# A change to a kernel

A Trainium2 kernel in Tile. Each change is traced through the code before it is run; then its result is given, and at the end why.

## The inputs

From the reference program:

~~~python
D_MODEL = 1024
BATCH = 1
SEQ = 1024
DEPTH = 1
CHUNK = 64
Q_BLOCK = 128
PLE_DIM = 256
ROPE_THETA = 10000.0
DA_HEADS = 4
DA_QK_DIM = 64
DA_V_DIM = 128
DA_QK_W = DA_HEADS * 2 * DA_QK_DIM
DA_V_W = DA_HEADS * DA_V_DIM
ML_HEADS = 4
ML_DIM = 128
ML_W = ML_HEADS * ML_DIM
ML_CONV = 4
D_FF = 2816
FF_CONV = 3
EPS = 1e-6
IN_SIZES = (DA_QK_W, DA_QK_W, DA_V_W, 2 * ML_W, ML_W, ML_W, 2 * ML_HEADS, D_MODEL, D_MODEL)
N_IN = DA_QK_W * 2 + DA_V_W + 2 * ML_W + ML_W + ML_W + 2 * ML_HEADS + 2 * D_MODEL
kernel_name = "diffattn_mlstm_gated_hybrid_block"
_first_inputs = setup_inputs
_narrow_inputs = setup_inputs
~~~

The reference program's inputs, by name, type and shape:

~~~text
x: float32 [1, 1024, 1024]
p: float32 [1, 1, 1024, 256]
norm1_g: float32 [1, 1024]
w_in: float32 [1, 1024, 5640]
b_if: float32 [1, 8]
conv_m_w: float32 [1, 4, 1024]
lam_q1: float32 [1, 64]
lam_k1: float32 [1, 64]
lam_q2: float32 [1, 64]
lam_k2: float32 [1, 64]
da_norm_g: float32 [1, 128]
ml_norm_g: float32 [1, 128]
w_ya: float32 [1, 512, 1024]
w_yb: float32 [1, 512, 1024]
w_o: float32 [1, 1024, 1024]
norm2_g: float32 [1, 1024]
w_up: float32 [1, 1024, 5632]
conv_f_w: float32 [1, 3, 2816]
conv_f_b: float32 [1, 2816]
w_down: float32 [1, 2816, 1024]
w_ple: float32 [1, 256, 1024]
w_pg: float32 [1, 1024, 1024]
final_g: float32 [1024]
~~~

## The kernel

This version passes the check below. Parts that the changes do not touch are left out, as marked.

~~~python
import math
from contextlib import ExitStack
import numpy as np
import concourse.bass as bass
import concourse.tile as tile
from concourse import mybir
from concourse._compat import with_exitstack
F32 = mybir.dt.float32
F32R = mybir.dt.float32r
AF = mybir.ActivationFunctionType
ALU = mybir.AluOpType
AX = mybir.AxisListType
PSUM = bass.MemoryType.PSUM
DRAM = bass.MemoryType.DRAM
P = 128
D = 1024
S = 1024
HALF = 512
KD = D // P
NTB = S // P
H = 4
CHUNK = 64
PLE = 256
D_FF = 2816
NFF = D_FF // P
# ... lines 26 to 28 left out
NEG = -3.0e38
MASKED = -1.0e30
T_Q, T_K, T_VA, T_QM, T_KM, T_VM, T_OM, T_GA, T_GB = 0, 4, 8, 12, 16, 20, 24, 28, 36
_VEC_COLS = {}
_vec_n = 0
for _name, _w in (
    ("g1", KD), ("g2", KD), ("gf", KD),
    ("cm", 8 * 4), ("cf", NFF * 3), ("cb", NFF),
    ("gda", 1), ("gml", 1), ("bi", 1), ("bf", 1),
):
    _VEC_COLS[_name] = (_vec_n, _vec_n + _w)
    _vec_n += _w
N_VEC = _vec_n
@with_exitstack
def block_kernel(ctx: ExitStack, tc: tile.TileContext, a: dict, out: bass.AP):
    nc = tc.nc
    PE, ACT, DVE, POOL, SP = nc.tensor, nc.scalar, nc.vector, nc.gpsimd, nc.sync
    cst = ctx.enter_context(tc.tile_pool(name="cst", bufs=1))
    wp = ctx.enter_context(tc.tile_pool(name="wp", bufs=3))
# ... lines 48 to 59 stand in the diff
    ident = cst.tile([P, P], F32, tag="ident", name="ident")
    SP.dma_start(out=ident, in_=a["ident"])
    ones = cst.tile([P, P], F32, tag="ones", name="ones")
    DVE.memset(ones, 1.0)
    mhalf = cst.tile([P, NTB], F32, tag="mhalf", name="mhalf")
    DVE.memset(mhalf, -0.5)
# ... lines 66 to 75 stand in the diff
            (lo_eng or DVE).tensor_tensor(out=lo, in0=src, in1=hi.bitcast(F32), op=ALU.subtract)
        else:
            ACT.activation(out=hi, in_=src, func=AF.Copy, scale=scale)
            DVE.scalar_tensor_tensor(
                out=lo, in0=src, scalar=scale, in1=hi.bitcast(F32), op0=ALU.mult, op1=ALU.subtract)
    def load_w(dram, nk, cols=P, lo_eng=None):
        pieces = []
        k0 = 0
        while k0 < nk:
            n = min(4, nk - k0)
            wf = wp.tile([P, 4, P], F32, tag="wf", name="wf")
            wh = wp.tile([P, 4, P], F32R, tag="wh", name="wh")
            wl = wp.tile([P, 4, P], F32R, tag="wl", name="wl")
            SP.dma_start(out=wf[:, :n, :cols], in_=dram[:, k0:k0 + n, :])
            split(wh[:, :n, :cols], wl[:, :n, :cols], wf[:, :n, :cols], lo_eng=lo_eng or POOL)
            for k in range(n):
# ... lines 92 to 110 stand in the diff
        for i, tb in enumerate(tbs):
            PE.matmul(pcol[:, i:i + 1], ss[:, i * P:(i + 1) * P], ones[:, 0:1], start=True, stop=True)
        ms = cst.tile([P, NTB], F32, tag="rms_ms", name="ms")
        DVE.tensor_scalar(out=ms[:, :n], in0=pcol[:, :n], scalar1=1.0 / D, scalar2=EPS, op0=ALU.mult, op1=ALU.add)
        POOL.tensor_tensor(out=dst[:, tbs[0]:tbs[0] + n], in0=ms[:, :n], in1=mhalf[:, :n], op=ALU.pow)
    def rms_bcast(cols, tbs, dst, name):
        for q in range(0, len(tbs), 4):
            pbc = mid(f"pbc_{name}")
            for i, tb in enumerate(tbs[q:q + 4]):
                dg = cst.tile([P, P], F32, tag="rms_dg", name="dg", bufs=2)
                DVE.tensor_scalar(out=dg, in0=ident, scalar1=cols[:, tb:tb + 1], scalar2=None, op0=ALU.mult)
                PE.matmul(pbc[:, i * P:(i + 1) * P], ones, dg, start=True, stop=True)
            n = len(tbs[q:q + 4])
            ACT.activation(out=dst[:, q * P:(q + n) * P], in_=pbc[:, :n * P], func=AF.Copy)
    def sumsq(ss, src, first, pool, n=S):
        if first:
            ACT.activation(out=ss, in_=src, func=AF.Square)
        else:
            sq = pool.tile([P, n], F32, tag="sq", name="sq")
            ACT.activation(out=sq, in_=src, func=AF.Square)
            POOL.tensor_tensor(out=ss, in0=ss, in1=sq, op=ALU.add)
    ALL_TB = list(range(NTB))
    rstd = cst.tile([P, S], F32, tag="rstd", name="rstd1")
    rcol = cst.tile([P, NTB], F32, tag="rcol", name="rcol")
    first = {t: load_w(a["w_in"][t], KD, lo_eng=DVE) for t in (T_Q,)}
    xg = []
    with tc.tile_pool(name="ld", bufs=3) as ld:
        ss = ld.tile([P, S], F32, tag="ss", name="ss1", bufs=1)
        for k in range(KD):
            xt = ld.tile([P, S], F32, tag="xt", name="xt", bufs=6)
            SP.dma_start(out=xt, in_=a["xT"][k * P:(k + 1) * P, :])
            hi = xp.tile([P, S], F32R, tag="X", name="xh")
            lo = xp.tile([P, S], F32R, tag="X", name="xl")
            DVE.tensor_scalar(out=hi, in0=xt, scalar1=v("g1", k), scalar2=None, op0=ALU.mult)
            DVE.scalar_tensor_tensor(out=lo, in0=xt, scalar=v("g1", k), in1=hi.bitcast(F32),
                                     op0=ALU.mult, op1=ALU.subtract)
            sumsq(ss, xt, k == 0, ld)
# ... lines 148 to 201 stand in the diff
        PE.transpose(pr[0:32, P:2 * P], gcf[:, 32:64], ident)
        ig, fx = rows[0], rows[1]
        DVE.tensor_scalar(out=ig, in0=pr[0:32, 0:P], scalar1=v("bi")[0:32], scalar2=None, op0=ALU.add)
        DVE.tensor_scalar(out=fx, in0=pr[0:32, P:2 * P], scalar1=v("bf")[0:32], scalar2=None, op0=ALU.add)
        y, z, z2, pz = rows[2:6]
        DVE.scalar_tensor_tensor(out=y, in0=fx, scalar=-1.0, in1=fx, op0=ALU.mult, op1=ALU.max)
        ACT.activation(out=y, in_=y, func=AF.Exp, scale=-1.0)
        DVE.tensor_scalar(out=z, in0=y, scalar1=2.0, scalar2=None, op0=ALU.add)
        DVE.reciprocal(out=z, in_=z)
        DVE.tensor_tensor(out=z, in0=z, in1=y, op=ALU.mult)
        DVE.tensor_tensor(out=z2, in0=z, in1=z, op=ALU.mult)
        DVE.tensor_scalar(out=pz, in0=z2, scalar1=1.0 / 15.0, scalar2=None, op0=ALU.mult)
        for d in (13, 11, 9, 7, 5, 3):
            DVE.scalar_tensor_tensor(out=pz, in0=pz, scalar=1.0 / d, in1=z2, op0=ALU.add, op1=ALU.mult)
        DVE.scalar_tensor_tensor(out=pz, in0=pz, scalar=1.0, in1=z, op0=ALU.add, op1=ALU.mult)
        DVE.tensor_scalar(out=fx, in0=fx, scalar1=0.0, scalar2=None, op0=ALU.min)
        DVE.scalar_tensor_tensor(out=fx, in0=pz, scalar=-2.0, in1=fx, op0=ALU.mult, op1=ALU.add)
        b, u, ml = rows[2], rows[0], rows[3]
        DVE.tensor_tensor_scan(out=b, data0=ones[0:32, :], data1=fx, initial=0.0, op0=ALU.mult, op1=ALU.add)
        DVE.tensor_tensor(out=u, in0=ig, in1=b, op=ALU.subtract)
        DVE.tensor_tensor_scan(out=ml, data0=u, data1=u, initial=NEG, op0=ALU.max, op1=ALU.max)
# ... lines 223 to 231 stand in the diff
                out=mp[:, h * 8 + 1:h * 8 + 8], data0=el[:, h * 8:h * 8 + 7],
# ... lines 233 to 239 stand in the diff
        DVE.tensor_tensor(out=bm, in0=b, in1=nm_, op=ALU.subtract)
        ACT.activation(out=wi, in_=nm_, func=AF.Exp, bias=mpc)
        ACT.activation(out=em, in_=bm, func=AF.Exp, scale=-1.0)
        ACT.activation(out=wk, in_=u, func=AF.Exp, bias=nm_[:, P - 1:P])
        SP.dma_start(out=bc_d[0], in_=nm_)
        SP.dma_start(out=bc_d[1], in_=wi)
        pt = mid("pt")
        for i, r in enumerate((u, wk, em)):
            PE.transpose(pt[:, i * 32:(i + 1) * 32], r, ident[0:32, 0:32])
        ACT.activation(out=mg.rearrange("p a b -> p (a b)"), in_=pt[:, 0:96], func=AF.Copy)
# ... lines 250 to 256 stand in the diff
        SP.dma_start(out=sc_, in_=a["lam"].partition_broadcast(P))
        tab_c = at.tile([P, S], F32, tag="tabc", name="tab_c")
        tab_s = at.tile([P, S], F32, tag="tabs", name="tab_s")
        SP.dma_start(out=tab_c, in_=a["rope_c"])
        SP.dma_start(out=tab_s, in_=a["rope_s"])
        lp = at.tile([P, 2, 64], F32, tag="oh", name="lp", bufs=2)
        lr = at.tile([P, 2], F32, tag="lr", name="lr")
        lv = sc_.rearrange("p (m two d) -> p m two d", m=2, two=2)
        DVE.tensor_tensor(out=lp, in0=lv[:, :, 0, :], in1=lv[:, :, 1, :], op=ALU.mult)
        DVE.tensor_reduce(out=lr, in_=lp, axis=AX.X, op=ALU.add)
        ACT.activation(out=lr, in_=lr, func=AF.Exp)
# ... lines 268 to 340 stand in the diff
                    pt = mid("pt")
                    for j in range(j0, j1):
                        PE.transpose(pt[:, (j - j0) * P:(j - j0 + 1) * P], es[0][:, j * P:(j + 1) * P], ident)
                    ACT.activation(out=wT[:, j0 * P:j1 * P], in_=pt[:, :(j1 - j0) * P], func=AF.Copy)
                pav = mid("pav")
                for j in range(qb + 1):
                    PE.matmul(pav[:, :P], wT[:, j * P:(j + 1) * P], va[:, j, :], start=(j == 0), stop=(j == qb))
                oh = at.tile([P, P], F32, tag="oh", name="oh", bufs=2)
                DVE.tensor_scalar(out=oh, in0=pav[:, :P], scalar1=rr[:, 0:1], scalar2=None, op0=ALU.mult)
                s2 = at.tile([P, 1], F32, tag="s2", name="s2", bufs=3)
                osq = at.tile([P, P], F32, tag="osq", name="osq", bufs=2)
                ACT.activation(out=osq, in_=oh, func=AF.Square, accum_out=s2)
                DVE.tensor_scalar(out=s2, in0=s2, scalar1=1.0 / P, scalar2=EPS, op0=ALU.mult, op1=ALU.add)
                rn = at.tile([P, 1], F32, tag="rn", name="rn", bufs=3)
                POOL.tensor_tensor(out=rn, in0=s2, in1=mhalf[:, 0:1], op=ALU.pow)
# ... lines 356 to 366 stand in the diff
    yp = yp_ctx.enter_context(tc.tile_pool(name="yp", bufs=16))
    ao_hl = []
    for h in range(H):
        hi = yp.tile([P, S], F32R, tag="y", name="aoh")
        lo = yp.tile([P, S], F32R, tag="y", name="aol")
        split(hi, lo, aos[h])
        ao_hl.append((hi, lo))
# ... lines 374 to 410 stand in the diff
            dec = mw.tile([P, NTB], F32, tag="dec", name="dec", bufs=2)
            DVE.tensor_copy(out=dec, in_=wb.rearrange("p (c t) -> p c t", c=NTB)[:, :, P - 1])
            POOL.tensor_tensor(out=wb, in0=wb, in1=qT, op=ALU.mult)
            xb = work("xb")
            SP.dma_start(out=xb, in_=bc_d[0, g, :].rearrange("c t -> (c t)").partition_broadcast(P))
            xv = xb.rearrange("p (c t) -> p c t", c=NTB)
            POOL.tensor_tensor(out=xv, in0=xv, in1=mask.unsqueeze(1).to_broadcast([P, NTB, P]), op=ALU.add)
# ... lines 418 to 439 stand in the diff
                cs = slice(c * P, (c + 1) * P)
                pn = mid("pn")
                PE.matmul(pn[:, :P + 1], xb[:, cs], v1[:, c, :], start=True, stop=(c == 0))
                if c:
                    PE.matmul(pn[:, :P + 1], wb[:, cs], C, start=False, stop=True)
                ACT.activation(out=num[:, c, :], in_=pn[:, :P + 1], func=AF.Copy)
# ... lines 446 to 452 stand in the diff
                        DVE.scalar_tensor_tensor(out=Cn, in0=C, scalar=dec[:, c:c + 1], in1=pc[:, :P + 1],
                                                 op0=ALU.mult, op1=ALU.add)
                    C = Cn
            def col(name):
                return mw.tile([P, NTB], F32, tag=name, name=name, bufs=2)
            rd, mu, var = col("rd"), col("mu"), col("var")
            DVE.scalar_tensor_tensor(out=rd, in0=num[:, :, P], scalar=-1.0, in1=num[:, :, P], op0=ALU.mult, op1=ALU.max)
            DVE.tensor_tensor(out=rd, in0=rd, in1=mg[:, 2, g], op=ALU.max)
            DVE.reciprocal(out=rd, in_=rd)
            DVE.tensor_reduce(out=mu, in_=num[:, :, 0:P], axis=AX.X, op=ALU.add)
            DVE.tensor_scalar(out=mu, in0=mu, scalar1=-1.0 / P, scalar2=None, op0=ALU.mult)
            DVE.tensor_tensor(out=num[:, :, 0:P], in0=num[:, :, 0:P],
# ... lines 465 to 523 stand in the diff
        for h in range(KD):
            SP.dma_start(out=a["dbg"][h], in_=ya[h])
    xr = ctx.enter_context(tc.tile_pool(name="xr", bufs=8))
    hp = ctx.enter_context(tc.tile_pool(name="hp", bufs=16))
    x1, h2 = [], []
    with tc.tile_pool(name="n2", bufs=2) as n2:
        ss = n2.tile([P, S], F32, tag="ss", name="ss2", bufs=1)
# ... lines 531 to 544 stand in the diff
        rms_bcast(rcol, ALL_TB, rstd, "n2")
    with tc.tile_pool(name="ff", bufs=2) as ff:
        f0 = 0
# ... lines 548 to 580 stand in the diff
        hi = hp.tile([P, S], F32R, tag="h", name="x2h")
        lo = hp.tile([P, S], F32R, tag="h", name="x2l")
        split(hi, lo, x1[j])
        x2.append((hi, lo))
    with tc.tile_pool(name="fin", bufs=2) as fp:
        for k in range(PLE // P):
            t = xp.tile([P, S], F32, tag="X", name="pf")
            SP.dma_start(out=t, in_=a["pT"][k * P:(k + 1) * P, :])
            hi = xp.tile([P, S], F32R, tag="X", name="ph")
            lo = xp.tile([P, S], F32R, tag="X", name="pl")
            split(hi, lo, t)
            ph.append((hi, lo))
        for half in range(2):
            hs = slice(half * HALF, (half + 1) * HALF)
            tbs = ALL_TB[half * 4:half * 4 + 4]
            ss = fp.tile([P, HALF], F32, tag="ss", name="ss3", bufs=1)
# ... lines 597 to 609 stand in the diff
            rb = fp.tile([P, HALF], F32, tag="rb", name="rb")
            rms_bcast(rcol, tbs, rb, f"n3{half}")
            for j in range(KD):
                DVE.scalar_tensor_tensor(out=x1[j][:, hs], in0=x1[j][:, hs], scalar=v("gf", j), in1=rb,
                                         op0=ALU.mult, op1=ALU.mult)
                SP.dma_start(out=out[j * P:(j + 1) * P, hs], in_=x1[j][:, hs])
    ps_ctx.close()
def _tiles(w, order=None):
    k, n = w.shape
# ... lines 619 to 621 left out
def _layout(inp):
    f = {k: np.asarray(x) for k, x in inp.items()}
# ... lines 624 to 630 left out
    def put(name, arr):
        lo, hi = _VEC_COLS[name]
# ... lines 633 to 643 left out
    s_ = np.arange(P)
# ... lines 645 to 655 left out
        "w_ya": _tiles(f["w_ya"][0]),
        "w_yb": _tiles(f["w_yb"][0]),
        "w_o": _tiles(f["w_o"][0]),
        "w_up": _tiles(f["w_up"][0]),
        "w_down": _tiles(f["w_down"][0]),
# ... lines 661 to 677 left out
~~~

## The check

Each version is built for the chip and then run in the instruction-level simulator with its race detector on. The run must end, and the outputs must be finite and agree with the reference within bounds. A version can fail by a data race, a semaphore race, a deadlock, NaN or inf, wrong values, a read of memory that it has not written, or a refusal by the build. The simulator fills memory that was never written with NaN and refuses most reads of bytes that still belong to an earlier tile. Tile gives a tile its slot at its first write; tiles of one tag take their slots in the order in which the code first writes them, while other ready work may be reordered; a deadlock over slots is found when the kernel is built.

## Change 1, to the kernel above

~~~diff
--- before.py
+++ after.py
@@ -48,12 +48,11 @@
     xp = ctx.enter_context(tc.tile_pool(name="xp", bufs=16))
     ps_ctx = ExitStack()
     pools = {}
-    def psum_phase(tag, nbig, nmid):
+    def psum_phase(tag, **bufs):
         ps_ctx.close()
-        pools["big"] = ps_ctx.enter_context(tc.tile_pool(name=f"pb{tag}", bufs=nbig, space=PSUM))
-        if nmid:
-            pools["mid"] = ps_ctx.enter_context(tc.tile_pool(name=f"pm{tag}", bufs=nmid, space=PSUM))
-    psum_phase("a", 3, 2)
+        for kind, n in bufs.items():
+            pools[kind] = ps_ctx.enter_context(tc.tile_pool(name=f"ps_{kind}_{tag}", bufs=n, space=PSUM))
+    psum_phase("a", acc=2, mid=2, big=2)
     drp = ctx.enter_context(tc.tile_pool(name="drp", bufs=1, space=DRAM))
     vec = cst.tile([P, N_VEC], F32, tag="vec", name="vec")
     SP.dma_start(out=vec, in_=a["vecs"])
@@ -66,10 +65,14 @@
     def v(name, i=0, n=1):
         lo = _VEC_COLS[name][0] + i
         return vec[:, lo:lo + n]
+    def acc(name):
+        return pools["acc"].tile([P, HALF], F32, tag="acc", name=name)
+    def mid(name):
+        return pools["mid"].tile([P, HALF], F32, tag="mid", name=name)
     def big(name):
         return pools["big"].tile([P, S], F32, tag="big", name=name)
-    def mid(name):
-        return pools["mid"].tile([P, HALF], F32, tag="mid", name=name)
+    def half_slice(half):
+        return slice(half * HALF, (half + 1) * HALF)
     def split(hi, lo, src, scale=None, lo_eng=None):
         if scale is None:
             ACT.activation(out=hi, in_=src, func=AF.Copy)
@@ -92,19 +95,20 @@
                 pieces.append((wh[:, k, :cols], wl[:, k, :cols]))
             k0 += n
         return pieces
-    def gemm(ps, w, rhs, halves=(0, 1)):
-        for half in halves:
-            gemm_to(ps, half, w, rhs, half)
-    def gemm_to(ps, dst_half, w, rhs, half):
+    def gemm_half(w, rhs, half, name):
         n = len(w)
-        o = ps[:, dst_half * HALF:(dst_half + 1) * HALF]
-        c = slice(half * HALF, (half + 1) * HALF)
+        ps = acc(name)
+        c = half_slice(half)
         for k in range(n):
             wh, wl = w[k]
             xh, xl = rhs[k]
-            PE.matmul(o, wh, xh[:, c], start=(k == 0), stop=False)
-            PE.matmul(o, wh, xl[:, c], start=False, stop=False)
-            PE.matmul(o, wl, xh[:, c], start=False, stop=(k == n - 1))
+            PE.matmul(ps, wh, xh[:, c], start=(k == 0), stop=False)
+            PE.matmul(ps, wh, xl[:, c], start=False, stop=False)
+            PE.matmul(ps, wl, xh[:, c], start=False, stop=(k == n - 1))
+        return ps
+    def gemm(w, rhs, name, evict):
+        for half in range(2):
+            evict(half, half_slice(half), gemm_half(w, rhs, half, name))
     def rms_cols(ss, dst, tbs, name):
         pcol = mid(f"pcol_{name}")
         n = len(tbs)
@@ -148,54 +152,52 @@
             xg.append((hi, lo))
         rms_cols(ss, rcol, ALL_TB, "n1")
         rms_bcast(rcol, ALL_TB, rstd, "n1")
-    def z_tile(t, name):
+    def z_tile(t, name, evict):
         w = first.pop(t, None) or load_w(a["w_in"][t], KD)
-        ps = big(name)
-        gemm(ps, w, xg)
-        return ps
-    def tok_tile(t, tmp_pool, tmp_tag, tmp_bufs, pool, tag, width, name, bufs):
-        ps = z_tile(t, f"ps_{name}")
-        fm = tmp_pool.tile([P, S], F32, tag=tmp_tag, name="fm", bufs=tmp_bufs)
-        DVE.tensor_tensor(out=fm, in0=ps, in1=rstd, op=ALU.mult)
+        gemm(w, xg, name, evict)
+    def tok_tile(t, tmp, pool, tag, width, name, bufs):
         tk = pool.tile([P, NTB, width], F32, tag=tag, name=name, bufs=bufs)
-        for q in range(2):
+        def evict(half, c, ps):
+            fm = tmp()
+            DVE.tensor_tensor(out=fm[:, c], in0=ps, in1=rstd[:, c], op=ALU.mult)
             pt = mid("pt")
             for i in range(4):
-                tb = q * 4 + i
-                PE.transpose(pt[:, i * P:(i + 1) * P], fm[:, tb * P:(tb + 1) * P], ident)
+                PE.transpose(pt[:, i * P:(i + 1) * P], fm[:, (half * 4 + i) * P:(half * 4 + i + 1) * P], ident)
             ACT.activation(
-                out=tk[:, q * 4:(q + 1) * 4, 0:P],
+                out=tk[:, half * 4:half * 4 + 4, 0:P],
                 in_=pt.rearrange("p (a b) -> p a b", a=4), func=AF.Copy)
+        z_tile(t, f"ps_{name}", evict)
         return tk
     mg = cst.tile([P, 3, 32], F32, tag="mg", name="mg")
     bc_d = drp.tile([2, 32, P], F32, tag="bc_d", name="bc_d")
-    def mlstm_gates(gp, at):
-        wgf = gp.tile([P, KD, 8], F32, tag="wgf", name="wgf")
+    def mlstm_gates(at):
+        wgf = at.tile([P, KD, 8], F32, tag="oh", name="wgf", bufs=2)
         SP.dma_start(out=wgf, in_=a["w_g"])
-        wg = at.tile([P, S], F32R, tag="qk", name="wg", bufs=7)
+        wg = at.tile([P, S], F32R, tag="qk", name="wg", bufs=NQK)
         POOL.memset(wg.bitcast(F32), 0.0)
         wg = wg.rearrange("p (k c) -> p k c", k=KD)
         split(wg[:, :, 0:8], wg[:, :, 8:16], wgf)
-        pgt = big("pg")
+        g16 = at.tile([16, S], F32, tag="raw", name="g16", bufs=2)
         for half in range(2):
-            c = slice(half * HALF, (half + 1) * HALF)
+            c = half_slice(half)
+            pgt = acc("pg")
             for k in range(KD):
-                PE.matmul(pgt[:, c], wg[:, k, :], xg[k][0][:, c], start=(k == 0), stop=False)
-                PE.matmul(pgt[:, c], wg[:, k, :], xg[k][1][:, c], start=False, stop=(k == KD - 1))
-        g16 = at.tile([16, S], F32, tag="raw", name="g16", bufs=2)
-        ACT.activation(out=g16, in_=pgt[0:16, :], func=AF.Copy)
+                PE.matmul(pgt, wg[:, k, :], xg[k][0][:, c], start=(k == 0), stop=False)
+                PE.matmul(pgt, wg[:, k, :], xg[k][1][:, c], start=False, stop=(k == KD - 1))
+            ACT.activation(out=g16[:, c], in_=pgt[0:16, :], func=AF.Copy)
         pg = mid("pgT")
         for tb in range(NTB):
             PE.transpose(pg[:, tb * 16:(tb + 1) * 16], g16[:, tb * P:(tb + 1) * P], ident[0:16, 0:16])
         gl = at.tile([P, NTB, 8], F32, tag="osq", name="gl", bufs=2)
-        gc = gp.tile([P, 8, NTB], F32, tag="gc", name="gc")
+        gc = at.tile([P, 8, NTB], F32, tag="oh", name="gc", bufs=2)
         pgv = pg[:, :NTB * 16].rearrange("p (t g) -> p t g", t=NTB)
         ACT.activation(out=gl, in_=pgv[:, :, 8:16], func=AF.Copy)
         DVE.tensor_tensor(out=gl, in0=pgv[:, :, 0:8], in1=gl, op=ALU.add)
         DVE.tensor_tensor(
             out=gc, in0=gl.rearrange("p t g -> p g t"),
             in1=rcol.unsqueeze(1).to_broadcast([P, 8, NTB]), op=ALU.mult)
-        rows = [gp.tile([32, P], F32, tag=f"row{i}", name=f"row{i}") for i in range(6)]
+        rows_t = at.tile([32, S], F32, tag="sw", name="rows", bufs=1)
+        rows = [rows_t[:, i * P:(i + 1) * P] for i in range(6)]
         gcf = gc.rearrange("p g t -> p (g t)")
         pr = mid("pr")
         PE.transpose(pr[0:32, 0:P], gcf[:, 0:32], ident)
@@ -223,9 +225,9 @@
         pl = mid("pl")
         PE.transpose(pl[0:1, 0:32], ml[:, P - 1:P], ident[0:32, 0:32])
         PE.transpose(pl[0:1, 32:64], b[:, P - 1:P], ident[0:32, 0:32])
-        el = gp.tile([1, 64], F32, tag="el", name="el")
+        el = at.tile([1, 64], F32, tag="osq", name="el", bufs=2)
         DVE.tensor_copy(out=el, in_=pl[0:1, 0:64])
-        mp = gp.tile([1, 32], F32, tag="mp", name="mp")
+        mp = at.tile([1, 32], F32, tag="osq", name="mp", bufs=2)
         DVE.memset(mp, 0.0)
         for h in range(H):
             DVE.tensor_tensor_scan(
@@ -233,7 +235,7 @@
                 data1=el[:, 32 + h * 8:32 + h * 8 + 7], initial=0.0, op0=ALU.max, op1=ALU.add)
         pc = mid("pc")
         PE.matmul(pc[0:32, 0:1], mp, ones[0:1, 0:1], start=True, stop=True)
-        mpc = gp.tile([32, 1], F32, tag="mpc", name="mpc")
+        mpc = at.tile([32, 1], F32, tag="cc", name="mpc", bufs=3)
         DVE.tensor_copy(out=mpc, in_=pc[0:32, 0:1])
         nm_, bm, wi, em, wk = rows[4], rows[5], rows[1], rows[5], rows[2]
         DVE.tensor_scalar(out=nm_, in0=ml, scalar1=mpc, scalar2=-1.0, op0=ALU.max, op1=ALU.mult)
@@ -250,7 +252,8 @@
     vmp_ctx = ExitStack()
     vmp = vmp_ctx.enter_context(tc.tile_pool(name="vmp", bufs=4, side="right"))
     aop_ctx = ExitStack()
-    aop = aop_ctx.enter_context(tc.tile_pool(name="aop", bufs=4, side="right"))
+    aop = aop_ctx.enter_context(tc.tile_pool(name="aop", bufs=5, side="right"))
+    NQK = 9
     aos = []
     with tc.tile_pool(name="att", bufs=1) as at:
         sc_ = at.tile([P, 256], F32, tag="raw", name="lamv", bufs=2)
@@ -268,73 +271,91 @@
         neglam = at.tile([P, 1], F32, tag="neglam", name="neglam")
         DVE.tensor_tensor(out=neglam, in0=lr[:, 1:2], in1=lr[:, 0:1], op=ALU.subtract)
         DVE.tensor_scalar(out=neglam, in0=neglam, scalar1=-LAM_INIT, scalar2=None, op0=ALU.add)
-        def rope_tile(t, name, scale):
-            ps = z_tile(t, f"ps_{name}")
-            raw = at.tile([P, S], F32, tag="raw", name="raw", bufs=2)
-            DVE.scalar_tensor_tensor(out=raw, in0=ps, scalar=scale, in1=rstd, op0=ALU.mult, op1=ALU.mult)
-            sw = at.tile([P, S], F32, tag="sw", name="sw", bufs=1)
-            for g in range(4):
-                o = g ^ 1
-                SP.dma_start(out=sw[g * 32:(g + 1) * 32, :], in_=raw[o * 32:(o + 1) * 32, :])
-            POOL.tensor_tensor(out=raw, in0=raw, in1=tab_c, op=ALU.mult)
-            DVE.tensor_tensor(out=sw, in0=sw, in1=tab_s, op=ALU.mult)
-            DVE.tensor_tensor(out=raw, in0=raw, in1=sw, op=ALU.add)
-            return raw
+        def raw_tile(name="raw"):
+            return at.tile([P, S], F32, tag="raw", name=name, bufs=2)
         UP, DN = slice(0, 64), slice(64, 128)
         def qk_tile(name):
-            return at.tile([P, S], F32R, tag="qk", name=name, bufs=7)
+            return at.tile([P, S], F32R, tag="qk", name=name, bufs=NQK)
+        def rope_evict(scale, split_parts):
+            raw = raw_tile()
+            sw = at.tile([P, S], F32, tag="sw", name="sw", bufs=1)
+            def evict(half, c, ps):
+                r = raw[:, c]
+                DVE.scalar_tensor_tensor(out=r, in0=ps, scalar=scale, in1=rstd[:, c], op0=ALU.mult, op1=ALU.mult)
+                for g in range(4):
+                    o = g ^ 1
+                    SP.dma_start(out=sw[g * 32:(g + 1) * 32, c], in_=raw[o * 32:(o + 1) * 32, c])
+                POOL.tensor_tensor(out=r, in0=r, in1=tab_c[:, c], op=ALU.mult)
+                DVE.tensor_tensor(out=sw[:, c], in0=sw[:, c], in1=tab_s[:, c], op=ALU.mult)
+                DVE.tensor_tensor(out=r, in0=r, in1=sw[:, c], op=ALU.add)
+                split_parts(raw, c)
+            return evict
         def sub(out, in0, in1, eng=DVE):
             eng.tensor_tensor(out=out, in0=in0, in1=in1.bitcast(F32), op=ALU.subtract)
-        def split_q(rt):
+        def make_q(h):
             q0, q1 = qk_tile("q0"), qk_tile("q1")
-            ACT.activation(out=q0[UP], in_=rt[UP], func=AF.Copy)
-            ACT.activation(out=q1[DN], in_=rt[DN], func=AF.Copy)
-            sub(q0[DN], rt[UP], q0[UP])
-            sub(q1[UP], rt[DN], q1[DN])
+            def parts(rt, c):
+                ACT.activation(out=q0[UP, c], in_=rt[UP, c], func=AF.Copy)
+                ACT.activation(out=q1[DN, c], in_=rt[DN, c], func=AF.Copy)
+                sub(q0[DN, c], rt[UP, c], q0[UP, c])
+                sub(q1[UP, c], rt[DN, c], q1[DN, c])
+            z_tile(T_Q + h, "ps_q", rope_evict(0.125, parts))
             return q0, q1
-        def split_k(rt):
+        def make_k(h):
             k0, k1, kl = qk_tile("k0"), qk_tile("k1"), qk_tile("kl")
-            ACT.activation(out=k0[UP], in_=rt[UP], func=AF.Copy)
-            ACT.activation(out=k1[DN], in_=rt[DN], func=AF.Copy)
-            DVE.tensor_copy(out=k0[DN], in_=k0[UP].bitcast(F32))
-            DVE.tensor_copy(out=k1[UP], in_=k1[DN].bitcast(F32))
-            sub(kl[UP], rt[UP], k0[UP], POOL)
-            sub(kl[DN], rt[DN], k1[DN], POOL)
+            def parts(rt, c):
+                ACT.activation(out=k0[UP, c], in_=rt[UP, c], func=AF.Copy)
+                ACT.activation(out=k1[DN, c], in_=rt[DN, c], func=AF.Copy)
+                DVE.tensor_copy(out=k0[DN, c], in_=k0[UP, c].bitcast(F32))
+                DVE.tensor_copy(out=k1[UP, c], in_=k1[DN, c].bitcast(F32))
+                sub(kl[UP, c], rt[UP, c], k0[UP, c], POOL)
+                sub(kl[DN, c], rt[DN, c], k1[DN, c])
+            z_tile(T_K + h, "ps_k", rope_evict(1.0, parts))
             return (k0, k1), kl
-        for h in range(H):
-            if h == 2:
-                with tc.tile_pool(name="gp", bufs=1) as gp:
-                    mlstm_gates(gp, at)
-            qs = split_q(rope_tile(T_Q + h, "q", 0.125))
-            ks, kl = split_k(rope_tile(T_K + h, "k", 1.0))
-            va = tok_tile(T_VA + h, at, "raw", 2, at, "va", P, "va", 2)
-            aoh = aop.tile([P, S], F32, tag="aoh", name="aoh")
+        def make_va(h):
+            return tok_tile(T_VA + h, raw_tile, aop, "va", P, "va", 5)
+        def attend(h, qs, ks, kl, va):
+            aoh = aop.tile([P, S], F32, tag="va", name="aoh")
             for qb in range(NTB):
                 nk = (qb + 1) * P
-                es = []
+                qc = slice(qb * P, (qb + 1) * P)
                 rs = at.tile([P, 2], F32, tag="rsum", name="rsum", bufs=3)
-                for m in range(2):
-                    ps = big("ps_s")
-                    r = slice(64 * m, 64 * m + 64)
-                    for n0 in range(0, nk, HALF):
-                        n1 = min(nk, n0 + HALF)
-                        qc = slice(qb * P, (qb + 1) * P)
-                        PE.matmul(ps[:, n0:n1], qs[m][:, qc], ks[m][:, n0:n1], start=True, stop=False)
-                        PE.matmul(ps[:, n0:n1], qs[m][r, qc], kl[r, n0:n1], start=False, stop=True)
-                    DVE.memset(ps[0:CHUNK, nk - CHUNK:nk], NEG)
-                    nm = at.tile([P, 1], F32, tag="nmax", name="nmax", bufs=4)
-                    DVE.tensor_reduce(out=nm, in_=ps[:, :nk], axis=AX.X, op=ALU.max, negate=True)
-                    e = at.tile([P, S], F32, tag="e", name=f"e{m}", bufs=4)
-                    ACT.activation(out=e[:, :nk], in_=ps[:, :nk], func=AF.Exp, bias=nm, scale=1.0,
+                nm = at.tile([P, 2], F32, tag="nmax", name="nmax", bufs=3)
+                def scores(o, m, n0, n1):
+                    r = (UP, DN)[m]
+                    PE.matmul(o, qs[m][:, qc], ks[m][:, n0:n1], start=True, stop=False)
+                    PE.matmul(o, qs[m][r, qc], kl[r, n0:n1], start=False, stop=True)
+                def expo(m, e, s_):
+                    ACT.activation(out=e, in_=s_, func=AF.Exp, bias=nm[:, m:m + 1], scale=1.0,
                                    accum_out=rs[:, m:m + 1])
-                    es.append(e)
+                if nk <= HALF:
+                    ps = big("ps_s").rearrange("p (m k) -> p m k", m=2)
+                    for m in range(2):
+                        scores(ps[:, m, 0:nk], m, 0, nk)
+                    DVE.memset(ps[0:CHUNK, :, nk - CHUNK:nk], NEG)
+                    DVE.tensor_reduce(out=nm, in_=ps[:, :, :nk], axis=AX.X, op=ALU.max, negate=True)
+                    et = at.tile([P, S], F32, tag="e", name="e", bufs=4)
+                    es = [et[:, 0:nk], et[:, HALF:HALF + nk]]
+                    for m in range(2):
+                        expo(m, es[m], ps[:, m, :nk])
+                else:
+                    es = []
+                    for m in range(2):
+                        ps = big("ps_s")
+                        for n0 in range(0, nk, HALF):
+                            n1 = min(nk, n0 + HALF)
+                            scores(ps[:, n0:n1], m, n0, n1)
+                        DVE.memset(ps[0:CHUNK, nk - CHUNK:nk], NEG)
+                        DVE.tensor_reduce(out=nm[:, m:m + 1], in_=ps[:, :nk], axis=AX.X, op=ALU.max, negate=True)
+                        et = at.tile([P, S], F32, tag="e", name="e", bufs=4)
+                        expo(m, et[:, :nk], ps[:, :nk])
+                        es.append(et[:, :nk])
                 rr = at.tile([P, 2], F32, tag="rr", name="rr", bufs=3)
                 DVE.reciprocal(out=rr, in_=rs)
                 cc = at.tile([P, 1], F32, tag="cc", name="cc", bufs=3)
                 DVE.scalar_tensor_tensor(out=cc, in0=rs[:, 0:1], scalar=neglam, in1=rr[:, 1:2],
                                          op0=ALU.mult, op1=ALU.mult)
-                DVE.scalar_tensor_tensor(out=es[0][:, :nk], in0=es[1][:, :nk], scalar=cc, in1=es[0][:, :nk],
-                                         op0=ALU.mult, op1=ALU.add)
+                DVE.scalar_tensor_tensor(out=es[0], in0=es[1], scalar=cc, in1=es[0], op0=ALU.mult, op1=ALU.add)
                 wT = at.tile([P, S], F32, tag="wT", name="wT", bufs=2)
                 for j0 in range(0, qb + 1, 4):
                     j1 = min(qb + 1, j0 + 4)
@@ -356,11 +377,21 @@
                 DVE.tensor_scalar(out=oh, in0=oh, scalar1=rn, scalar2=1.0 - LAM_INIT, op0=ALU.mult, op1=ALU.mult)
                 po = mid("po")
                 PE.transpose(po[:, :P], oh, ident)
-                ACT.activation(out=aoh[:, qb * P:(qb + 1) * P], in_=po[:, :P], func=AF.Copy, scale=v("gda"))
+                ACT.activation(out=aoh[:, qc], in_=po[:, :P], func=AF.Copy, scale=v("gda"))
             aos.append(aoh)
+        qk = [(make_q(0), *make_k(0))]
+        vas = [make_va(0)]
+        for h in range(H):
+            if h + 1 < H:
+                qk.append((make_q(h + 1), *make_k(h + 1)))
+            attend(h, *qk[h], vas[h])
+            if h + 1 < H:
+                vas.append(make_va(h + 1))
+            if h == 2:
+                mlstm_gates(at)
         v1s = []
         for h in range(H):
-            v1 = tok_tile(T_VM + h, at, "raw", 2, vmp, "vm", P + 1, "v1", 4)
+            v1 = tok_tile(T_VM + h, raw_tile, vmp, "vm", P + 1, "v1", 4)
             DVE.memset(v1[:, :, P:P + 1], 1.0)
             v1s.append(v1)
     yp_ctx = ExitStack()
@@ -374,37 +405,47 @@
     aop_ctx.close()
     hm_hl = []
     ya = []
-    with tc.tile_pool(name="mw", bufs=9) as mw:
+    with tc.tile_pool(name="mw", bufs=4) as mw:
         mask = mw.tile([P, P], F32, tag="mask", name="mask", bufs=1)
         SP.dma_start(out=mask, in_=a["mask"])
         def work(name, w=S):
             return mw.tile([P, w], F32, tag="m", name=name)
+        def half_tile(name):
+            return mw.tile([P, HALF], F32, tag="sg", name=name, bufs=2)
         def conv_silu(t, name, scale):
-            ps = z_tile(t, f"ps_{name}")
-            zr = work("zr", S + 3)
-            DVE.memset(zr[:, 0:3], 0.0)
-            DVE.tensor_tensor(out=zr[:, 3:], in0=ps, in1=rstd, op=ALU.mult)
-            acc = work("acc")
+            cv = mw.tile([P, S], F32, tag="cv", name="cv", bufs=3)
             i = t - T_QM
-            DVE.tensor_scalar(out=acc, in0=zr[:, 3:], scalar1=v("cm", i * 4 + 3), scalar2=None, op0=ALU.mult)
-            for j in (2, 1, 0):
-                DVE.scalar_tensor_tensor(out=acc, in0=zr[:, j:j + S], scalar=v("cm", i * 4 + j), in1=acc,
-                                         op0=ALU.mult, op1=ALU.add)
-            sg = work("sg")
-            ACT.activation(out=sg, in_=acc, func=AF.Sigmoid)
-            if scale is None:
-                POOL.tensor_tensor(out=acc, in0=acc, in1=sg, op=ALU.mult)
-            else:
-                DVE.scalar_tensor_tensor(out=acc, in0=acc, scalar=scale, in1=sg, op0=ALU.mult, op1=ALU.mult)
-            return acc
-        def gate_sigmoid(t, name, dst):
-            ps = z_tile(t, f"ps_{name}")
-            DVE.tensor_tensor(out=dst, in0=ps, in1=rstd, op=ALU.mult)
-            ACT.activation(out=dst, in_=dst, func=AF.Sigmoid)
+            prev = []
+            def evict(half, c, ps):
+                zr = mw.tile([P, 3 + HALF], F32, tag="zr", name="zr", bufs=2)
+                DVE.tensor_tensor(out=zr[:, 3:], in0=ps, in1=rstd[:, c], op=ALU.mult)
+                if half:
+                    DVE.tensor_copy(out=zr[:, 0:3], in_=prev[0][:, HALF:HALF + 3])
+                prev.append(zr)
+                o = cv[:, c]
+                DVE.tensor_scalar(out=o, in0=zr[:, 3:], scalar1=v("cm", i * 4 + 3), scalar2=None, op0=ALU.mult)
+                for j in (2, 1, 0):
+                    d = 0 if half else 3 - j
+                    DVE.scalar_tensor_tensor(out=o[:, d:], in0=zr[:, j + d:j + HALF], scalar=v("cm", i * 4 + j),
+                                             in1=o[:, d:], op0=ALU.mult, op1=ALU.add)
+                sg = half_tile("sg")
+                ACT.activation(out=sg, in_=o, func=AF.Sigmoid)
+                if scale is None:
+                    POOL.tensor_tensor(out=o, in0=o, in1=sg, op=ALU.mult)
+                else:
+                    DVE.scalar_tensor_tensor(out=o, in0=o, scalar=scale, in1=sg, op0=ALU.mult, op1=ALU.mult)
+            z_tile(t, f"ps_{name}", evict)
+            return cv
+        def gate_sigmoid(t, name, then, tile_of):
+            def evict(half, c, ps):
+                g = tile_of(c)
+                DVE.tensor_tensor(out=g, in0=ps, in1=rstd[:, c], op=ALU.mult)
+                ACT.activation(out=g, in_=g, func=AF.Sigmoid)
+                then(half, c, g)
+            z_tile(t, f"ps_{name}", evict)
         def mlstm_head(h):
             v1 = v1s[h]
-            qT = conv_silu(T_QM + h, "qm", None)
-            kT = conv_silu(T_KM + h, "km", P ** -0.5)
+            qT, kT = qks[h]
             g = slice(h * 8, h * 8 + 8)
             wb = work("wb")
             SP.dma_start(out=wb, in_=bc_d[1, g, :].rearrange("c t -> (c t)").partition_broadcast(P))
@@ -418,22 +459,16 @@
             for c in range(NTB):
                 ACT.activation(out=xv[:, c, :], in_=xv[:, c, :], func=AF.Exp, bias=mg[:, 0, h * 8 + c:h * 8 + c + 1])
             kw = work("kw")
-            for q in range(2):
-                pt = mid("pt")
-                for i in range(4):
-                    c = q * 4 + i
-                    PE.transpose(pt[:, i * P:(i + 1) * P], kT[:, c * P:(c + 1) * P], ident)
-                for i in range(4):
-                    c = q * 4 + i
-                    ACT.activation(out=kw[:, c * P:(c + 1) * P], in_=pt[:, i * P:(i + 1) * P], func=AF.Copy,
-                                   scale=mg[:, 1, h * 8 + c:h * 8 + c + 1])
-                pS = mid("pS")
-                for i in range(4):
-                    c = q * 4 + i
-                    cs = slice(c * P, (c + 1) * P)
-                    PE.matmul(pS[:, i * P:(i + 1) * P], kT[:, cs], qT[:, cs], start=True, stop=True)
-                DVE.tensor_tensor(out=xb[:, q * HALF:(q + 1) * HALF], in0=pS,
-                                  in1=xb[:, q * HALF:(q + 1) * HALF], op=ALU.mult)
+            pS = big("pS")
+            pk = big("pk")
+            for c in range(NTB):
+                cs = slice(c * P, (c + 1) * P)
+                PE.matmul(pS[:, cs], kT[:, cs], qT[:, cs], start=True, stop=True)
+                PE.transpose(pk[:, cs], kT[:, cs], ident)
+            DVE.tensor_tensor(out=xb, in0=pS, in1=xb, op=ALU.mult)
+            DVE.tensor_tensor(
+                out=kw.rearrange("p (c d) -> p c d", c=NTB), in0=pk.rearrange("p (c d) -> p c d", c=NTB),
+                in1=mg[:, 1, g].unsqueeze(2).to_broadcast([P, NTB, P]), op=ALU.mult)
             num = work("num", NTB * (P + 1)).rearrange("p (c e) -> p c e", c=NTB)
             C = None
             for c in range(NTB):
@@ -446,7 +481,7 @@
                 if c < NTB - 1:
                     pc = mid("pc")
                     PE.matmul(pc[:, :P + 1], kw[:, cs], v1[:, c, :], start=True, stop=True)
-                    Cn = mw.tile([P, P + 1], F32, tag="C", name="C", bufs=3)
+                    Cn = mw.tile([P, P + 1], F32, tag="C", name="C", bufs=2)
                     if c == 0:
                         DVE.tensor_copy(out=Cn, in_=pc[:, :P + 1])
                     else:
@@ -465,59 +500,59 @@
                               in1=mu.unsqueeze(2).to_broadcast([P, NTB, P]), op=ALU.add)
             POOL.tensor_tensor(out=num[:, :, 0:P], in0=num[:, :, 0:P],
                                in1=rd.unsqueeze(2).to_broadcast([P, NTB, P]), op=ALU.mult)
-            sq = work("sq").rearrange("p (c e) -> p c e", c=NTB)
-            ACT.activation(out=sq, in_=num[:, :, 0:P], func=AF.Square)
-            DVE.tensor_reduce(out=var, in_=sq, axis=AX.X, op=ALU.add)
+            for c in range(NTB):
+                sq = mw.tile([P, P], F32, tag="sq", name="sq", bufs=1)
+                ACT.activation(out=sq, in_=num[:, c, 0:P], func=AF.Square, accum_out=var[:, c:c + 1])
             DVE.tensor_scalar(out=var, in0=var, scalar1=1.0 / P, scalar2=EPS, op0=ALU.mult, op1=ALU.add)
             POOL.tensor_tensor(out=var, in0=var, in1=mhalf, op=ALU.pow)
             POOL.tensor_tensor(out=num[:, :, 0:P], in0=num[:, :, 0:P],
                                in1=var.unsqueeze(2).to_broadcast([P, NTB, P]), op=ALU.mult)
-            om = work("om")
-            gate_sigmoid(T_OM + h, "om", om)
-            for q in range(2):
+            hi = yp.tile([P, S], F32R, tag="y", name="hmh")
+            lo = yp.tile([P, S], F32R, tag="y", name="hml")
+            def finish(half, c, om):
                 pt = mid("pt")
                 for i in range(4):
-                    PE.transpose(pt[:, i * P:(i + 1) * P], num[:, q * 4 + i, 0:P], ident)
-                hs = slice(q * HALF, (q + 1) * HALF)
-                DVE.scalar_tensor_tensor(out=om[:, hs], in0=pt, scalar=v("gml"), in1=om[:, hs],
-                                         op0=ALU.mult, op1=ALU.mult)
-            hi = yp.tile([P, S], F32R, tag="y", name="hmh")
-            lo = yp.tile([P, S], F32R, tag="y", name="hml")
-            split(hi, lo, om)
+                    PE.transpose(pt[:, i * P:(i + 1) * P], num[:, half * 4 + i, 0:P], ident)
+                DVE.scalar_tensor_tensor(out=om, in0=pt, scalar=v("gml"), in1=om, op0=ALU.mult, op1=ALU.mult)
+                split(hi[:, c], lo[:, c], om)
+            gate_sigmoid(T_OM + h, "om", finish, lambda c: half_tile("om"))
             hm_hl.append((hi, lo))
         def y_a(j):
-            w = load_w(a["w_ya"][j], 4)
-            ps = big("ps_ya")
-            gemm(ps, w, ao_hl)
             t = yp.tile([P, S], F32, tag="y", name="ya")
-            ACT.activation(out=t, in_=ps, func=AF.Copy)
+            gemm(load_w(a["w_ya"][j], 4), ao_hl, "ps_ya",
+                 lambda half, c, ps: ACT.activation(out=t[:, c], in_=ps, func=AF.Copy))
             ya.append(t)
-        mlstm_head(0)
+        def make_qk(h):
+            return conv_silu(T_QM + h, "qm", None), conv_silu(T_KM + h, "km", P ** -0.5)
+        qks = [make_qk(0)]
         for j in range(KD):
             y_a(j)
+        mlstm_head(0)
         for h in range(1, H):
+            qks.append(make_qk(h))
             mlstm_head(h)
         for j in range(KD):
-            t = work("sga")
-            gate_sigmoid(T_GA + j, "ga", t)
-            POOL.tensor_tensor(out=ya[j], in0=ya[j], in1=t, op=ALU.mult)
+            gate_sigmoid(
+                T_GA + j, "ga",
+                lambda half, c, g: POOL.tensor_tensor(out=ya[j][:, c], in0=ya[j][:, c], in1=g, op=ALU.mult),
+                lambda c: half_tile("sga"))
     vmp_ctx.close()
     merged = []
     with tc.tile_pool(name="cp", bufs=8) as cp:
         sgb = []
         for j in range(KD):
             t = cp.tile([P, S], F32, tag="sgb", name="sgb")
-            gate_sigmoid(T_GB + j, "gb", t)
+            gate_sigmoid(T_GB + j, "gb", lambda half, c, g: None, lambda c: t[:, c])
             sgb.append(t)
+        psum_phase("c", acc=6, mid=2)
         for j in range(KD):
-            w = load_w(a["w_yb"][j], 4)
-            ps = big("ps_yb")
-            gemm(ps, w, hm_hl)
-            DVE.tensor_tensor(out=sgb[j], in0=ps, in1=sgb[j], op=ALU.mult)
-            POOL.tensor_tensor(out=ya[j], in0=sgb[j], in1=ya[j], op=ALU.add)
             hi = xp.tile([P, S], F32R, tag="X", name="mh")
             lo = xp.tile([P, S], F32R, tag="X", name="ml")
-            split(hi, lo, ya[j])
+            def evict(half, c, ps):
+                DVE.tensor_tensor(out=sgb[j][:, c], in0=ps, in1=sgb[j][:, c], op=ALU.mult)
+                DVE.tensor_tensor(out=ya[j][:, c], in0=sgb[j][:, c], in1=ya[j][:, c], op=ALU.add)
+                split(hi[:, c], lo[:, c], ya[j][:, c])
+            gemm(load_w(a["w_yb"][j], 4), hm_hl, "ps_yb", evict)
             merged.append((hi, lo))
     yp_ctx.close()
     if "dbg" in a:
@@ -531,14 +566,13 @@
         for j in range(KD):
             t = xr.tile([P, S], F32, tag="x1", name="x1")
             SP.dma_start(out=t, in_=a["xT"][j * P:(j + 1) * P, :])
-            w = load_w(a["w_o"][j], KD)
-            ps = big("ps_o")
-            gemm(ps, w, merged)
-            DVE.tensor_tensor(out=t, in0=ps, in1=t, op=ALU.add)
             hi = hp.tile([P, S], F32R, tag="h", name="h2h")
             lo = hp.tile([P, S], F32R, tag="h", name="h2l")
-            split(hi, lo, t, scale=v("g2", j))
-            sumsq(ss, t, j == 0, n2)
+            def evict(half, c, ps):
+                DVE.tensor_tensor(out=t[:, c], in0=ps, in1=t[:, c], op=ALU.add)
+                split(hi[:, c], lo[:, c], t[:, c], scale=v("g2", j))
+                sumsq(ss[:, c], t[:, c], j == 0, n2, HALF)
+            gemm(load_w(a["w_o"][j], KD), merged, "ps_o", evict)
             x1.append(t)
             h2.append((hi, lo))
         rms_cols(ss, rcol, ALL_TB, "n2")
@@ -548,33 +582,34 @@
         for gn in FF_GROUPS:
             gated = []
             for t in range(f0, f0 + gn):
-                w = load_w(a["w_up"][t], KD)
-                pa = big("ps_a")
-                gemm(pa, w, h2)
-                ar = ff.tile([P, S + 2], F32, tag="ar", name="ar", bufs=1)
-                DVE.memset(ar[:, 0:2], 0.0)
-                DVE.tensor_tensor(out=ar[:, 2:], in0=pa, in1=rstd, op=ALU.mult)
                 ac = ff.tile([P, S], F32, tag="ac", name="ac")
-                DVE.tensor_scalar(out=ac, in0=ar[:, 2:], scalar1=v("cf", t * 3 + 2), scalar2=v("cb", t),
-                                  op0=ALU.mult, op1=ALU.add)
-                for j in (1, 0):
-                    DVE.scalar_tensor_tensor(out=ac, in0=ar[:, j:j + S], scalar=v("cf", t * 3 + j), in1=ac,
-                                             op0=ALU.mult, op1=ALU.add)
-                ACT.activation(out=ac, in_=ac, func=AF.Gelu_apprx_tanh)
-                POOL.tensor_tensor(out=ac, in0=ac, in1=rstd, op=ALU.mult)
-                w = load_w(a["w_up"][NFF + t], KD)
-                pgt = big("ps_g")
-                gemm(pgt, w, h2)
-                DVE.tensor_tensor(out=ac, in0=pgt, in1=ac, op=ALU.mult)
+                prev = []
+                def evict_a(half, c, ps):
+                    ar = ff.tile([P, 2 + HALF], F32, tag="ar", name="ar")
+                    DVE.tensor_tensor(out=ar[:, 2:], in0=ps, in1=rstd[:, c], op=ALU.mult)
+                    if half:
+                        DVE.tensor_copy(out=ar[:, 0:2], in_=prev[0][:, HALF:HALF + 2])
+                    prev.append(ar)
+                    o = ac[:, c]
+                    DVE.tensor_scalar(out=o, in0=ar[:, 2:], scalar1=v("cf", t * 3 + 2), scalar2=v("cb", t),
+                                      op0=ALU.mult, op1=ALU.add)
+                    for j in (1, 0):
+                        d = 0 if half else 2 - j
+                        DVE.scalar_tensor_tensor(out=o[:, d:], in0=ar[:, j + d:j + HALF], scalar=v("cf", t * 3 + j),
+                                                 in1=o[:, d:], op0=ALU.mult, op1=ALU.add)
+                    ACT.activation(out=o, in_=o, func=AF.Gelu_apprx_tanh)
+                    POOL.tensor_tensor(out=o, in0=o, in1=rstd[:, c], op=ALU.mult)
+                gemm(load_w(a["w_up"][t], KD), h2, "ps_a", evict_a)
                 hi = xp.tile([P, S], F32R, tag="X", name="gh")
                 lo = xp.tile([P, S], F32R, tag="X", name="gl")
-                split(hi, lo, ac)
+                def evict_g(half, c, ps):
+                    DVE.tensor_tensor(out=ac[:, c], in0=ps, in1=ac[:, c], op=ALU.mult)
+                    split(hi[:, c], lo[:, c], ac[:, c])
+                gemm(load_w(a["w_up"][NFF + t], KD), h2, "ps_g", evict_g)
                 gated.append((hi, lo))
             for j in range(KD):
-                w = load_w(a["w_down"][j][:, f0:f0 + gn, :], gn)
-                ps = big("ps_d")
-                gemm(ps, w, gated)
-                DVE.tensor_tensor(out=x1[j], in0=ps, in1=x1[j], op=ALU.add)
+                gemm(load_w(a["w_down"][j][:, f0:f0 + gn, :], gn), gated, "ps_d",
+                     lambda half, c, ps: DVE.tensor_tensor(out=x1[j][:, c], in0=ps, in1=x1[j][:, c], op=ALU.add))
             f0 += gn
     x2, ph = [], []
     for j in range(KD):
@@ -597,13 +632,11 @@
             for j in range(KD):
                 wple = load_w(a["w_ple"][j], PLE // P, lo_eng=DVE)
                 wpg = load_w(a["w_pg"][j], KD, lo_eng=DVE)
-                pp = big("ps_p")
-                gemm(pp, wple, ph, halves=(half,))
-                gemm_to(pp, 1 - half, wpg, x2, half)
+                pg = gemm_half(wpg, x2, half, "ps_pg")
                 sg = fp.tile([P, HALF], F32, tag="sg", name="sgp")
-                oc = slice((1 - half) * HALF, (2 - half) * HALF)
-                ACT.activation(out=sg, in_=pp[:, oc], func=AF.Sigmoid)
-                DVE.tensor_tensor(out=sg, in0=pp[:, hs], in1=sg, op=ALU.mult)
+                ACT.activation(out=sg, in_=pg, func=AF.Sigmoid)
+                pp = gemm_half(wple, ph, half, "ps_p")
+                DVE.tensor_tensor(out=sg, in0=pp, in1=sg, op=ALU.mult)
                 POOL.tensor_tensor(out=x1[j][:, hs], in0=x1[j][:, hs], in1=sg, op=ALU.add)
                 sumsq(ss, x1[j][:, hs], j == 0, fp, HALF)
             rms_cols(ss, rcol, tbs, f"n3{half}")
~~~

### Trace

1. The hunks in order:
- PSUM pools: `psum_phase("a", acc=2, mid=2, big=2)`.
- Helpers `acc`, `half_slice`, `gemm_half`, and `gemm` with an `evict` callback.
- `tok_tile` and `mlstm_gates`: tags `oh`, `osq`, `sw`, `cc` replace pool `gp`.
- `aop` gets 5 buffers and `NQK = 9`.
- Rope, `make_q`, `make_k`: per half.
- `attend`: tags `e`, `nmax`, `va`; a paired path for short rows. The head loop is pipelined.
- `mw`: 4 `m` buffers, new tags `cv`, `zr`, `sg`, `sq`; the kT transposes and kT/qT products go to `big`.
- `y_a` moves ahead of `mlstm_head(0)`; phase c has `acc=6, mid=2`.
- w_o, the feed-forward and the final stage evict by halves.

2. PSUM banks. `acc` and `mid` tiles hold 512 fp32, one bank each; `big` takes two. Phase a: 2 + 2 + 2×2 = 8. Phase c: 6 + 2 = 8, matching the eight banks the Trainium skill's PSUM page gives. Is `big` used after phase c? Later code calls only `gemm`, `gemm_half` and `mid`. Each matmul output is at most 512 columns inside one bank. Closed.

3. SBUF in the attention phase is tight, so bytes per partition, padded to 32.
- cst: 608 + 512 + 512 + 32 + 32 + 1024 + 4096 + 32 + 384 = 7232. wp 18432, xp 65536; base 91200.
- vmp 4×4128 = 16512; aop 5×4096 = 20480.
- att: tables 8192, qk 36864, raw 8192, sw 4096, e 16384, wT 8192, oh and osq 2048, lr and neglam 64, six small tags of three 576; together 84608.
- Sum 212800, barely under 224 − 16 KiB, about 208 KiB.
Does some reservation eat what is left? The version before, in its mLSTM phase, needs 91200 + 16512 + yp 65536 + mw (9×4128 + 512 + 3×544 + 256 = 39552) = 212800, the same number, and it builds. It fits.

4. The new mw: m 16512, mask 512, sg 4096, cv 12288, zr 2×2080, C 1088, sq 512, columns 256; 39424, less than 39552. The `n2` and `ff` tiles change little: `ar` goes from one of 1026 columns to two of 514, and `n2`'s `sq` halves. Closed.

5. Slots of `qk`. Each head writes q0, q1, k0, k1, kl. Heads 0 and 1 make ten tiles against nine slots: kl(1) needs a slot that only the end of `attend(0)` frees, and `attend(0)` is written later. Is that a cycle? `attend(0)` reads head 0's five tiles and `vas[0]`, made before the loop. Its tags `e`, `wT`, `oh`, `big`, `mid` have no earlier tile waiting on kl(1). K(1)'s raw tile stays held by the kl subtraction, but `attend(0)` uses no `raw`; `sw` is read only before the split, so it frees. `attend(0)` is ready work that can run ahead, then kl(1) gets its slot.
Middle trip: kl(2) waits for `attend(1)`, which needs va(1); its `raw` tiles come before q2's in order. kl(3) waits for `attend(2)`, which needs va(2), likewise before q3's raw. `wg` comes after kl(3), with head 2's slots freed. No cycle.

6. Slots of `va`: order va0, aoh0, va1, aoh1, va2, aoh2, va3, aoh3 over five. aoh2 takes va0's slot, va3 takes va1's, aoh3 takes va2's after `attend(2)`. At the end va3 plus four aoh make five. Closed.

7. Gates tiles. `gl`, `el`, `mp` run through `osq` with two slots: mp takes gl's after `gc` is formed, el is still held. `wgf` and `gc` fit `oh`; `mpc` fits `cc`. `rows_t` takes `sw` after K(3)'s use, and no later rope needs it. Six row slices of 128 columns are disjoint in a 1024-column tile, with the old reuse order. All row inputs start at partition 0, so the quadrant hazard of the Trainium skill's VectorE page does not arise.

8. Attention values. qb=0: nk=128; scores go to `ps[:, 0, 0:128]` and `ps[:, 1, 0:128]`, banks 0 and 1, so one pair's start flag does not touch the other. memset covers columns 64:128 of both; reduce gives `nm` [P,2]; `es` are `et[:, 0:128]` and `et[:, 512:640]`. qb=3: nk=512, `et[:, 512:1024]`, in range. qb=7: the long branch, two 512 chunks per m. The transposes read `es[0]` only to (qb+1)·128 = nk, all written. No unwritten bytes reach wT.

9. Rope halves. `sw[..., c]` is filled by four DMAs from `raw[..., c]` before the POOL multiply overwrites it; tracked as a write after read. `kl[DN]` on DVE has both inputs starting at partition 64. Closed.

10. Conv halves. Half 0 never writes `zr[:, 0:3]`: is it read? With d = 3−j the read starts at j+3−j = 3, and lengths are 509+j on both sides. Half 1 copies `prev[0][:, 512:515]`, the last three data columns, then d=0. `prev[0]` lives in a two-slot tag, and the two halves take exactly two. For `ar`: start 2, copy 512:514. Right in both.

11. mLSTM. `pS` and `pk` are two `big` tiles in two slots. DVE takes pS with SBUF xb, and pk with SBUF mg: one PSUM input each, within the PSUM page's limit. `mg[:, 1, g]` broadcast equals the per-chunk scale. wb, xb, kw, num fill the four `m` slots; the next head's wb waits on consumers only. `cv` with three: k(1) takes a slot of head 0. `var` columns come from eight `accum_out` writes, all before its use.

12. yp: ao pairs 8 + ya 8 = 16, so every `y_a` has a slot; hm tiles reuse ao slots after the last ya gemm. Merged `X` tiles wait on xg, whose last readers are the GB gemms written before. In the final stage wple (1) and wpg (2) fill three weight slots, and both gemms then release them. Lambdas over `j` are called inside the same trip.

13. Forecast: no fault was met. The riskiest new access is kl(1)'s first write with the slots full; `vas = [make_va(0)]` ahead of the loop lets `attend(0)` finish without it. The tight attention space equals a sum that already builds. The version should pass.

Verdict before the run: it passes the check (chance of passing: 85 in 100).

### Result

The version passed the check.

## Why change 1 passed

A near version deadlocked:

~~~text
DeadlockException: Deadlock detected!
Tile ya_3830 (needed by I-3850, InstActivation from kernel.py::523) is waiting for a slot of tag 'y' of pool 'yp' (bufs=16); all of that tag's slots are held by aoh_3222, aoh_3226, aoh_3230, aoh_3234, aol_3223, aol_3227, aol_3231, aol_3235, hmh_3534, hml_3535, ya_3620, ya_3655, ya_3690, ya_3725, ya_3760, ya_3795.
Tile ps_ya_3872 (needed by I-3873, InstMatmult from kernel.py::105) is waiting for a slot of tag 'acc' of pool 'ps_acc_a' (bufs=2); all of that tag's slots are held by ps_ya_3837, ps_ya_3851.
[cut]
~~~

From that version to this one:

~~~diff
--- before.py
+++ after.py
@@ -526,7 +526,7 @@
             return conv_silu(T_QM + h, "qm", None), conv_silu(T_KM + h, "km", P ** -0.5)
         qks = [make_qk(0)]
-        mlstm_head(0)
         for j in range(KD):
             y_a(j)
+        mlstm_head(0)
         for h in range(1, H):
             qks.append(make_qk(h))
~~~

The tightest place is tag `y` of pool `yp`, `bufs=16`. The `aoh`/`aol` pairs hold 8 slots until the last `y_a` gemm has read `ao_hl`. Each `ya` is held until the w_yb phase.

With `y_a` ahead of `mlstm_head(0)`, 8 + 8 = 16, so all eight evictions get a slot. The last gemm then frees the 8 `ao` slots, and four heads need exactly 4 × 2 = 8 for `hmh` and `hml`.

In the near version `mlstm_head(0)` comes first, making 8 + 2 + 8 = 18. Its message lists 8 ao tiles, `hmh_3534`, `hml_3535` and six `ya`. The seventh, `ya_3830`, waits. Its halves stay in both `acc` banks (`ps_ya_3837`, `ps_ya_3851`), so `ps_ya_3872` cannot start. That one is the eighth `y_a`'s first half, and its gemm must read `ao_hl` before any ao slot frees.

The kernel before the change also put `mlstm_head(0)` first. There `psum_phase("a", 3, 2)` gave three `big` tiles, so the seventh and eighth gemms could finish without eviction and release the ao slots. With `acc=2` that room is gone.

The rule is in the message: a first write waits until a slot of its tag is free.

On a chip. No chip run of this version is shown, and a pass in the simulator leaves that open.

The trace in hindsight. The forecast was right. Step 12 decided it: "ao pairs 8 + ya 8 = 16, so every `y_a` has a slot; hm tiles reuse ao slots after the last ya gemm". That is the count the near version breaks with 18. Step 13 put the greatest risk in `kl(1)` instead; the pass settles that slot order too, and that the tight sum of step 3 fits. No step rested on left-out lines.

To carry over. When eviction moves from whole-tile PSUM buffers to fewer half-tile ones, recount the destination tag's slots in first-write order. Check that the last reader of the old tiles can still run while an earlier eviction waits for a slot.
